# Regrouping the MoE gate/up matmul columns from four PSUM banks to three, with the matching SiLU and product steps

A Trainium2 kernel in raw Bass, reviewed for correctness before it was run.

## The reference

~~~python
import math
import jax
import jax.numpy as jnp
from jax import lax
import numpy as np
D_MODEL = 1024
BATCH = 1
SEQ = 512
DEPTH = 2
DEC_BATCH = 8
DEC_SEQ = 8
PAST_LEN = 1024
PAGE_SIZE = 128
HEAD_DIM = 64
GLA_HEADS = D_MODEL // 256
GLA_DV = 64
GLA_DK = 32
GLA_RANK = 16
GLA_TAU = 16.0
HGRN_HEADS = D_MODEL // 256
HGRN_DK = 64
HGRN_DV = 64
ATT_HEADS = D_MODEL // 128
DILATED_GROUPS = ((128, 1), (512, 4), (2048, 16))
WINDOW_MAX = 2048
ROT_DIM = HEAD_DIM // 4
ROPE_THETA = 500000.0
CHUNK = 64
D_FF = 2816
N_EXPERTS = 8
TOP_K = 2
D_FF_EXPERT = 1408
EPS = 1e-6
MIX_WIDTH = GLA_HEADS * GLA_DV + HGRN_HEADS * HGRN_DV + ATT_HEADS * HEAD_DIM
IN_SPLITS = (
    GLA_HEADS * GLA_DK,
    GLA_HEADS * GLA_DK,
    GLA_HEADS * GLA_DV,
    GLA_RANK,
    GLA_HEADS * GLA_DV,
    HGRN_HEADS * HGRN_DK,
    HGRN_HEADS * HGRN_DK,
    HGRN_HEADS * HGRN_DV,
    HGRN_HEADS * HGRN_DV,
    ATT_HEADS * HEAD_DIM,
    ATT_HEADS * HEAD_DIM,
    ATT_HEADS * HEAD_DIM,
)
N_IN = sum(IN_SPLITS)
N_DENSE = (DEPTH + 1) // 2
N_MOE = DEPTH // 2
kernel_name = 'hymba_gla_hgrn2_dilated_decoder_step'
def rmsnorm(x, g):
    xf = x.astype(jnp.float32)
    y = xf * lax.rsqrt(jnp.mean(xf * xf, axis=-1, keepdims=True) + EPS)
    return (y * g.astype(jnp.float32)).astype(x.dtype)
def rope_partial(x, pos):
    half = ROT_DIM // 2
    inv_freq = ROPE_THETA ** (-jnp.arange(0, ROT_DIM, 2, dtype=jnp.float32) / ROT_DIM)
    ang = pos.astype(jnp.float32)[:, None] * inv_freq[None, :]
    cos = jnp.cos(ang)[None, :, None, :]
    sin = jnp.sin(ang)[None, :, None, :]
    xf = x.astype(jnp.float32)
    x1, x2, rest = xf[..., :half], xf[..., half:ROT_DIM], xf[..., ROT_DIM:]
    return jnp.concatenate([x1 * cos - x2 * sin, x2 * cos + x1 * sin, rest], axis=-1).astype(x.dtype)
def gated_linear_chunked(q, k, v, log_a, s0, chunk):
    B, L, H, K = q.shape
    V = v.shape[-1]
    n = L // chunk
    def blocks(t):
        return t.astype(jnp.float32).reshape(B, n, chunk, H, t.shape[-1]).transpose(1, 0, 2, 3, 4)
    causal = jnp.tril(jnp.ones((chunk, chunk), dtype=bool))[None, :, :, None, None]
    def step(S, inp):
        qc, kc, vc, gc = inp
        b = jnp.cumsum(gc, axis=1)
        decay = jnp.exp(jnp.where(causal, b[:, :, None] - b[:, None, :], -jnp.inf))
        A = jnp.einsum('btshk,bshk->btsh', decay * qc[:, :, None], kc)
        o = (jnp.einsum('btsh,bshv->bthv', A, vc)
             + jnp.einsum('bthk,bhkv->bthv', qc * jnp.exp(b), S))
        b_last = b[:, -1]
        S = (jnp.exp(b_last)[..., None] * S
             + jnp.einsum('bshk,bshv->bhkv', kc * jnp.exp(b_last[:, None] - b), vc))
        return S, o
    S, o = lax.scan(step, s0.astype(jnp.float32), (blocks(q), blocks(k), blocks(v), blocks(log_a)))
    o = o.transpose(1, 0, 2, 3, 4).reshape(B, L, H, V)
    return o, S
def combine_dilations(parts):
    m_all = jnp.stack([p[0] for p in parts])
    m_top = jnp.max(m_all, axis=0)
    w = jnp.exp(m_all - m_top)
    den = jnp.sum(w * jnp.stack([p[1] for p in parts]), axis=0)
    num = jnp.sum(w[..., None] * jnp.stack([p[2] for p in parts]), axis=0)
    return num / den[..., None]
def dilated_attention_prompt(q, k, v):
    B, S, H, Dh = q.shape
    scale = Dh ** -0.5
    parts = []
    for window, dil in DILATED_GROUPS:
        band = window // dil
        L = S // dil
        nb = -(-L // band)
        Lp = nb * band
        def residues(t):
            t = t.reshape(B, L, dil, H, Dh).transpose(0, 2, 1, 3, 4)
            t = jnp.pad(t, ((0, 0), (0, 0), (0, Lp - L), (0, 0), (0, 0)))
            return t.reshape(B, dil, nb, band, H, Dh)
        def with_prev(t):
            prev = jnp.concatenate([jnp.zeros_like(t[:, :, :1]), t[:, :, :-1]], axis=2)
            return jnp.concatenate([prev, t], axis=3)
        qr = residues(q)
        kk = with_prev(residues(k))
        vv = with_prev(residues(v))
        s = jnp.einsum('brnqhd,brnkhd->brnhqk', qr, kk).astype(jnp.float32) * scale
        qi = jnp.arange(band)[:, None]
        ki = jnp.arange(2 * band)[None, :]
        rel = band + qi - ki
        valid = ((rel >= 0) & (rel <= band))[None] & ((jnp.arange(nb)[:, None, None] > 0) | (ki >= band)[None])
        s = jnp.where(valid[:, None], s, -jnp.inf)
        m = jnp.max(s, axis=-1)
        p = jnp.exp(s - m[..., None])
        den = jnp.sum(p, axis=-1)
        num = jnp.einsum('brnhqk,brnkhd->brnqhd', p, vv.astype(jnp.float32))
        def back(t):
            t = t.reshape((B, dil, Lp) + t.shape[4:])[:, :, :L]
            t = jnp.moveaxis(t, 1, 2)
            return t.reshape((B, S) + t.shape[3:])
        parts.append((back(jnp.moveaxis(m, 3, 4)), back(jnp.moveaxis(den, 3, 4)), back(num)))
    return combine_dilations(parts)
def dilated_attention_sample(q, k, v, kbuf, vbuf):
    B, T, H, Dh = q.shape
    buf = kbuf.shape[1]
    scale = Dh ** -0.5
    kc = jnp.concatenate([kbuf.astype(k.dtype), k], axis=1)
    vc = jnp.concatenate([vbuf.astype(v.dtype), v], axis=1)
    parts = []
    for window, dil in DILATED_GROUPS:
        band = window // dil
        idx = buf + jnp.arange(T)[:, None] - dil * jnp.arange(band + 1)[None, :]
        valid = idx >= 0
        idx = jnp.maximum(idx, 0)
        kg = kc[:, idx]
        vg = vc[:, idx]
        s = jnp.einsum('bthd,btkhd->bthk', q, kg).astype(jnp.float32) * scale
        s = jnp.where(valid[None, :, None, :], s, -jnp.inf)
        m = jnp.max(s, axis=-1)
        p = jnp.exp(s - m[..., None])
        parts.append((m, jnp.sum(p, axis=-1), jnp.einsum('bthk,btkhd->bthd', p, vg.astype(jnp.float32))))
    return combine_dilations(parts), kc[:, T:], vc[:, T:]
def token_mixers(h, pos, s_gla0, s_hgrn0, kbuf, vbuf, w_in, gla_w_gate_up, gla_b_gate, gla_norm_g,
                 lower_bound, hgrn_norm_g, q_norm_g, k_norm_g):
    B, L, _ = h.shape
    f32 = jnp.float32
    proj = h @ w_in
    offsets = [int(o) for o in np.cumsum(IN_SPLITS)[:-1]]
    (a_q, a_k, a_v, a_lr, a_g, b_q, b_f, b_i, b_g, c_q, c_k, c_v) = jnp.split(proj, offsets, axis=-1)
    def heads(t, n):
        return t.reshape(B, L, n, -1)
    chunk = CHUNK if L % CHUNK == 0 else L
    log_alpha = jax.nn.log_sigmoid((a_lr @ gla_w_gate_up + gla_b_gate).astype(f32)) / GLA_TAU
    o_a, s_gla = gated_linear_chunked(heads(a_q, GLA_HEADS).astype(f32) * GLA_DK ** -0.5,
                                      heads(a_k, GLA_HEADS), heads(a_v, GLA_HEADS),
                                      heads(log_alpha, GLA_HEADS), s_gla0, chunk)
    o_a = rmsnorm(o_a, gla_norm_g) * jax.nn.silu(heads(a_g, GLA_HEADS).astype(f32))
    lb = lower_bound.astype(f32)
    z = b_f.astype(f32)
    log_f = jnp.log(lb + (1.0 - lb) * jax.nn.sigmoid(z))
    key = (1.0 - lb) * jax.nn.sigmoid(-z)
    o_b, s_hgrn = gated_linear_chunked(heads(jax.nn.silu(b_q.astype(f32)), HGRN_HEADS),
                                       heads(key, HGRN_HEADS), heads(b_i, HGRN_HEADS),
                                       heads(log_f, HGRN_HEADS), s_hgrn0, chunk)
    o_b = rmsnorm(o_b, hgrn_norm_g) * jax.nn.silu(heads(b_g, HGRN_HEADS).astype(f32))
    q = rope_partial(rmsnorm(heads(c_q, ATT_HEADS), q_norm_g), pos)
    k = rope_partial(rmsnorm(heads(c_k, ATT_HEADS), k_norm_g), pos)
    v = heads(c_v, ATT_HEADS)
    if kbuf is None:
        o_c = dilated_attention_prompt(q, k, v)
        keep = min(WINDOW_MAX, L)
        k_new, v_new = k[:, L - keep:], v[:, L - keep:]
    else:
        o_c, k_new, v_new = dilated_attention_sample(q, k, v, kbuf, vbuf)
    mixed = jnp.concatenate([o_a.reshape(B, L, -1), o_b.reshape(B, L, -1), o_c.reshape(B, L, -1)],
                            axis=-1).astype(h.dtype)
    return mixed, s_gla.astype(s_gla0.dtype), s_hgrn.astype(s_hgrn0.dtype), k_new, v_new
def swiglu(h, w_gate, w_up, w_down):
    return (jax.nn.silu(h @ w_gate) * (h @ w_up)) @ w_down
def moe_swiglu(h, w_router, w_gate, w_up, w_down):
    logits = (h @ w_router).astype(jnp.float32)
    top_v, top_i = lax.top_k(logits, TOP_K)
    gates = jax.nn.softmax(top_v, axis=-1)
    combine_w = jnp.sum(jax.nn.one_hot(top_i, N_EXPERTS, dtype=jnp.float32) * gates[..., None], axis=-2)
    out = jnp.zeros(h.shape, jnp.float32)
    for e in range(N_EXPERTS):
        out = out + combine_w[..., e:e + 1] * swiglu(h, w_gate[e], w_up[e], w_down[e]).astype(jnp.float32)
    return out.astype(h.dtype)
def setup_inputs(seed: int = 0) -> dict:
    key = jax.random.key(seed)
    ks = jax.random.split(key, 24)
    buf = min(WINDOW_MAX, PAST_LEN)
    def nrm(k, shape, scale):
        return jax.random.normal(k, shape, jnp.float32) * scale
    return {
        'x_prompt': nrm(ks[0], (BATCH, SEQ, D_MODEL), 1.0),
        'x_sample': nrm(ks[1], (DEC_BATCH, DEC_SEQ, D_MODEL), 1.0),
        'state_gla': nrm(ks[2], (DEPTH, DEC_BATCH, GLA_HEADS, GLA_DK, GLA_DV), 0.5),
        'state_hgrn': nrm(ks[3], (DEPTH, DEC_BATCH, HGRN_HEADS, HGRN_DK, HGRN_DV), 0.5),
        'cache_k_win': nrm(ks[4], (DEPTH, DEC_BATCH, buf, ATT_HEADS, HEAD_DIM), 1.0),
        'cache_v_win': nrm(ks[5], (DEPTH, DEC_BATCH, buf, ATT_HEADS, HEAD_DIM), 1.0),
        'norm_mix_g': 1.0 + nrm(ks[6], (DEPTH, D_MODEL), 0.02),
        'w_in': nrm(ks[7], (DEPTH, D_MODEL, N_IN), D_MODEL ** -0.5),
        'gla_w_gate_up': nrm(ks[8], (DEPTH, GLA_RANK, GLA_HEADS * GLA_DK), GLA_RANK ** -0.5),
        'gla_b_gate': nrm(ks[9], (DEPTH, GLA_HEADS * GLA_DK), 0.1),
        'gla_norm_g': 1.0 + nrm(ks[10], (DEPTH, GLA_DV), 0.02),
        'hgrn_lb_logits': nrm(ks[11], (DEPTH, HGRN_HEADS * HGRN_DK), 0.5),
        'hgrn_norm_g': 1.0 + nrm(ks[12], (DEPTH, HGRN_DV), 0.02),
        'attn_q_norm_g': 1.0 + nrm(ks[13], (DEPTH, HEAD_DIM), 0.02),
        'attn_k_norm_g': 1.0 + nrm(ks[14], (DEPTH, HEAD_DIM), 0.02),
        'w_out': nrm(ks[15], (DEPTH, MIX_WIDTH, D_MODEL), MIX_WIDTH ** -0.5),
        'norm_ffn_g': 1.0 + nrm(ks[16], (DEPTH, D_MODEL), 0.02),
        'ffn_w_gate': nrm(ks[17], (N_DENSE, D_MODEL, D_FF), D_MODEL ** -0.5),
        'ffn_w_up': nrm(ks[18], (N_DENSE, D_MODEL, D_FF), D_MODEL ** -0.5),
        'ffn_w_down': nrm(ks[19], (N_DENSE, D_FF, D_MODEL), D_FF ** -0.5),
        'moe_w_router': nrm(ks[20], (N_MOE, D_MODEL, N_EXPERTS), D_MODEL ** -0.5),
        'moe_w_gate': nrm(ks[21], (N_MOE, N_EXPERTS, D_MODEL, D_FF_EXPERT), D_MODEL ** -0.5),
        'moe_w_up': nrm(ks[22], (N_MOE, N_EXPERTS, D_MODEL, D_FF_EXPERT), D_MODEL ** -0.5),
        'moe_w_down': nrm(ks[23], (N_MOE, N_EXPERTS, D_FF_EXPERT, D_MODEL), D_FF_EXPERT ** -0.5),
    }
def reference(x_prompt, x_sample, state_gla, state_hgrn, cache_k_win, cache_v_win, norm_mix_g, w_in,
              gla_w_gate_up, gla_b_gate, gla_norm_g, hgrn_lb_logits, hgrn_norm_g, attn_q_norm_g,
              attn_k_norm_g, w_out, norm_ffn_g, ffn_w_gate, ffn_w_up, ffn_w_down, moe_w_router,
              moe_w_gate, moe_w_up, moe_w_down):
    lb_w = jax.nn.softmax(hgrn_lb_logits.astype(jnp.float32), axis=0)
    lower_bounds = jnp.cumsum(lb_w, axis=0) - lb_w[0]
    b_p, l_p = x_prompt.shape[0], x_prompt.shape[1]
    pos_p = jnp.arange(l_p, dtype=jnp.int32)
    pos_s = PAST_LEN + jnp.arange(x_sample.shape[1], dtype=jnp.int32)
    zero_gla = jnp.zeros((b_p, GLA_HEADS, GLA_DK, GLA_DV), x_prompt.dtype)
    zero_hgrn = jnp.zeros((b_p, HGRN_HEADS, HGRN_DK, HGRN_DV), x_prompt.dtype)
    xp, xs = x_prompt, x_sample
    gla_p, hgrn_p, kw_p, vw_p = [], [], [], []
    gla_s, hgrn_s, kw_s, vw_s = [], [], [], []
    for layer in range(DEPTH):
        mix_w = (w_in[layer], gla_w_gate_up[layer], gla_b_gate[layer], gla_norm_g[layer],
                 lower_bounds[layer], hgrn_norm_g[layer], attn_q_norm_g[layer], attn_k_norm_g[layer])
        mixed, sg, sh, kw, vw = token_mixers(rmsnorm(xp, norm_mix_g[layer]), pos_p, zero_gla, zero_hgrn,
                                             None, None, *mix_w)
        xp = xp + mixed @ w_out[layer]
        gla_p.append(sg)
        hgrn_p.append(sh)
        kw_p.append(kw)
        vw_p.append(vw)
        mixed, sg, sh, kw, vw = token_mixers(rmsnorm(xs, norm_mix_g[layer]), pos_s, state_gla[layer],
                                             state_hgrn[layer], cache_k_win[layer], cache_v_win[layer], *mix_w)
        xs = xs + mixed @ w_out[layer]
        gla_s.append(sg)
        hgrn_s.append(sh)
        kw_s.append(kw)
        vw_s.append(vw)
        j = layer // 2
        if layer % 2 == 0:
            xp = xp + swiglu(rmsnorm(xp, norm_ffn_g[layer]), ffn_w_gate[j], ffn_w_up[j], ffn_w_down[j])
            xs = xs + swiglu(rmsnorm(xs, norm_ffn_g[layer]), ffn_w_gate[j], ffn_w_up[j], ffn_w_down[j])
        else:
            xp = xp + moe_swiglu(rmsnorm(xp, norm_ffn_g[layer]), moe_w_router[j], moe_w_gate[j], moe_w_up[j], moe_w_down[j])
            xs = xs + moe_swiglu(rmsnorm(xs, norm_ffn_g[layer]), moe_w_router[j], moe_w_gate[j], moe_w_up[j], moe_w_down[j])
    return (xp, xs, jnp.stack(gla_p), jnp.stack(hgrn_p), jnp.stack(kw_p), jnp.stack(vw_p),
            jnp.stack(gla_s), jnp.stack(hgrn_s), jnp.stack(kw_s), jnp.stack(vw_s))
_drawn_inputs = setup_inputs
def setup_inputs(seed=0):
    import zlib
    import numpy as np
    out = dict(_drawn_inputs(seed))
    spreads = {}
    factors = {'hgrn_norm_g': 2.97, 'attn_q_norm_g': 3.314, 'attn_k_norm_g': 2.849}
    for name, (base, spread) in spreads.items():
        noise = np.random.default_rng([zlib.crc32(name.encode()), seed]).standard_normal(out[name].shape)
        drawn = base * np.exp(spread * noise) if base else spread * noise
        out[name] = jnp.asarray(drawn.astype(out[name].dtype))
    for name, factor in factors.items():
        out[name] = (out[name] * factor).astype(out[name].dtype)
    return out
~~~

## The kernel before

This version passed the check below.

Parts that the change does not touch are left out, as marked.

~~~python
from contextlib import ExitStack
import numpy as np
import concourse.bass as bass
from concourse import mybir
F32 = mybir.dt.float32
F32R = mybir.dt.float32r
U32 = mybir.dt.uint32
ALU = mybir.AluOpType
ACT = mybir.ActivationFunctionType
AX = mybir.AxisListType
P = 128
D_MODEL, SEQ, DEPTH, NB, DEC, PAST = 1024, 512, 2, 8, 8, 1024
NS = NB * DEC
T = SEQ + NS
HALF = T // 2
KC = D_MODEL // P
TT = SEQ // P
EPS = 1e-6
HEADS_A = HEADS_B = 4
DK_A, DK_B, DV, DH = 32, 64, 64, 64
AH = 8
GROUPS = ((128, 1), (512, 4), (2048, 16))
RANK = 16
FE = 11
EXPERTS = (2, 8)
BLK = 16
NBLK = P // BLK
SUB = 4
R = 6
SLOT = FE * P
JOBS = [("lr", 0), ("bf", 0), ("bq", 1), ("aq", 0), ("bf", 1), ("gu", 0), ("bq", 0), ("ak", 0)]
# ... lines 32 to 40 left out
JOBS.append(("g", 3))
NJ = len(JOBS)
JOB_AT = {j: n for n, j in enumerate(JOBS)}
HAS_W = [k not in ("gu", "s", "r") for k, _ in JOBS]
HAS_ACT = [k in ("bf", "bq", "g", "c", "s") for k, _ in JOBS]
HAS_DVE = [k not in ("c", "bq", "g") for k, _ in JOBS]
ACT_N = np.cumsum(HAS_ACT).tolist()
DVE_N = np.cumsum(HAS_DVE).tolist()
NFEAT = sum(HAS_W)
NV = 8
U_IN = NV + NFEAT
U_OUT = KC
U_EXP = 2 * FE + KC
RING0 = [0, U_IN + U_OUT + EXPERTS[0] * U_EXP]
NVU = NV - 2
UD0 = [0, NVU + U_OUT + EXPERTS[0] * U_EXP]
UD_ITEMS = UD0[1] + NVU + U_OUT
PF0 = [0, U_OUT + EXPERTS[0] * KC]
ITEMS = ([("eb", 0), ("kd", 0), ("qt", 0)] + [("kt", i) for i in range(1, NBLK)]
         + [("sj", 0), ("h8", 0), ("h4", 0)] + [("pj", j) for j in range(SUB)])
NI = len(ITEMS)
FIRST, REST = ITEMS[:2 + NBLK], ITEMS[2 + NBLK:]
EARLY = 5
SOON = 3
N_ROW = 1 + SUB
ITEM_AT = {x: n for n, x in enumerate(ITEMS)}
CAP = 160
N_EXP = 8
PER_EXP = -(-T // CAP)
MAX_ITEMS = N_EXP + 2 * T // CAP
CAP2 = CAP - P
CH = FE * P // 4
HID = 2 * CH
TURNED = (range(0, HID // P), range(HID // P, FE))
U_FIRST = 2 * KC + len(TURNED[0])
U_BODY = 2 * KC + FE
NR = 9
NW = 3
assert U_BODY % NR == 0 and U_FIRST % NW == 0 and (U_BODY - U_FIRST) % R == 0
UNIT_WIDTH = [4 * CH] * KC + [D_MODEL] * len(TURNED[1]) + [4 * CH] * KC + [D_MODEL] * len(TURNED[0])
FIRST_WIDTH = UNIT_WIDTH[0:KC] + UNIT_WIDTH[KC + len(TURNED[1]):]
NSPLIT = 3
AHEAD = 2
assert U_EXP % NSPLIT == 0
CT = 3
CT_HEADS = (4, 2, 2)
CONSTS = [("ones", P), ("lnc", SEQ), ("smask", PAST), ("smask_new", NB * NS), ("cos", T), ("sin", T), ("mask16", P),
          ("mask8", NS), ("ident", P), ("bones", P),
          ("rot", P), ("reset", T), ("maskb", NB), ("riota", 8), ("before", P), ("slots", MAX_ITEMS), ("tokens", TT + 1), ("heads4", 4), ("heads2", 2),
          ("to_row", P + BLK - 1), ("of_row16", P), ("of_row8", NS)]
COFF, _o = {}, 0
for _n, _w in CONSTS:
    COFF[_n] = (_o, _w)
    _o += _w
NCONST = _o
VECS = [("g_mix", KC), ("g_ffn", KC), ("b_gate", 1), ("g_gla", 1), ("g_hgrn", 1), ("g_q", 1), ("g_k", 1)]
VOFF, _o = {}, 0
for _n, _w in VECS:
    VOFF[_n] = (_o, _w)
    _o += _w
NVEC = _o
def multiplicity(dist):
    n = np.zeros(dist.shape, np.float64)
    for window, dil in GROUPS:
        n += (dist >= 0) & (dist <= window) & (dist % dil == 0)
    return n
def log_mult(dist, valid):
    n = np.where(valid, multiplicity(dist), 0)
    return np.where(n > 0, np.log(np.maximum(n, 1)), -1e30).astype(np.float32)
def shape_constants():
# ... lines 111 to 125 left out
    pos = np.concatenate([np.arange(SEQ), np.tile(PAST + np.arange(DEC), NB)]).astype(np.float32)
# ... lines 127 to 162 left out
def build(nc, d):
    ctx = ExitStack()
    with ctx:
        def sb(name, cols):
            return ctx.enter_context(nc.sbuf_tensor(name, [P, cols], F32))
        def sem(name):
            return ctx.enter_context(nc.semaphore(name))
        def tiles(ap, n):
            return ap.rearrange("p (n t) -> p n t", n=n)
        X = tiles(sb("residual", KC * T), KC)
        ring = tiles(sb("weight_ring", R * SLOT), R)
        C = sb("constants", NCONST)
        const = {n: C[:, o:o + w] for n, (o, w) in COFF.items()}
        VEC = sb("vectors", DEPTH * NVEC)
        LB = sb("lower_bounds", 32)
        WU = sb("gla_gate_up", DEPTH * P)
        SM = sb("small", 64 + CT * 12)
        item_tab = ctx.enter_context(nc.sbuf_tensor("item_table", [1, MAX_ITEMS + 2], mybir.dt.int32))
        N_LIN, N_SCR = 13 * T, 12736
        N_PROJ = 7 * T
        with ExitStack() as over:
            over.enter_context(nc.sbuf_tensor("below_proj_1", [P, (TT + 1) * D_MODEL + N_LIN], F32))
            Ph = tiles(over.enter_context(nc.sbuf_tensor("proj_in_hi", [P, KC * T], F32R)), KC)
            over.enter_context(nc.sbuf_tensor("below_proj_2", [P, 8 * T + N_PROJ], F32))
            Pl = tiles(over.enter_context(nc.sbuf_tensor("proj_in_lo", [P, KC * T], F32R)), KC)
            Uh, Ul = (tiles(over.enter_context(nc.sbuf_tensor(n, [P, 2 * 1024], F32R)), 2) for n in ("proj_weights_hi", "proj_weights_lo"))
        with ExitStack() as over:
            Hh, Hl = (tiles(over.enter_context(nc.sbuf_tensor(n, [P, KC * T], F32R)), KC) for n in ("ffn_in_hi", "ffn_in_lo"))
            hidh, hidl = (tiles(over.enter_context(nc.sbuf_tensor(n, [P, FE * T], F32R)), FE) for n in ("hidden_hi", "hidden_lo"))
            ft = tiles(over.enter_context(nc.sbuf_tensor("ffn_temps", [P, 4 * T], F32)), 4)
            Wh, Wl = (tiles(over.enter_context(nc.sbuf_tensor(n, [P, NSPLIT * SLOT], F32R)), NSPLIT) for n in ("weights_hi", "weights_lo"))
        with ExitStack() as over:
            over.enter_context(nc.sbuf_tensor("below_expert_1", [P, (TT + 1) * D_MODEL + N_LIN + KC * T + 64], F32))
            HTh, HTl = (tiles(over.enter_context(nc.sbuf_tensor(n, [P, FE * P], F32R)), FE) for n in ("hidden_turned_hi", "hidden_turned_lo"))
            over.enter_context(nc.sbuf_tensor("below_expert_2", [P, 8 * T - 64 - 2 * FE * P], F32))
            EWh, EWl = (tiles(over.enter_context(nc.sbuf_tensor(n, [P, NW * SLOT], F32R)), NW) for n in ("expert_weights_hi", "expert_weights_lo"))
            Xh, Xl = (tiles(over.enter_context(nc.sbuf_tensor(n, [P, KC * P], F32R)), KC) for n in ("item_in_hi", "item_in_lo"))
        V = tiles(sb("values", (TT + 1) * D_MODEL), TT + 1)
        LIN = sb("linear", N_LIN)
        Q, K, B = (tiles(LIN[:, i * 3 * T:(i + 1) * 3 * T], 3) for i in range(3))
        G = tiles(LIN[:, 9 * T:13 * T], 4)
        H = tiles(sb("normed_or_mixed", KC * T), KC)
        mix = H
        qk_ = sb("attn_qk", 8 * T)
        QK = tiles(qk_, 8)
        SCR = sb("scratch", N_SCR)
        def vec(L, name):
            o, w = VOFF[name]
            return VEC[:, L * NVEC + o:L * NVEC + o + w]
        def carve(base, *sizes):
            out, o = [], 0
            for s in sizes:
# ... lines 215 to 223 left out
        oml = LB[:, 4:8]
        e0, e1s, rinvs = (tiles(x, 2) for x in carve(SCR, 2 * T, 2 * T, 2 * T))
        rtmp = SCR[:, 6 * T:7 * T]
        lr_sb = G[0:RANK, 3, :]
        sq = tiles(SCR[:, 64:64 + 4 * T], 4)
        rinv = SCR[:, 5 * T:6 * T]
        (qe_, kdt_, kt_, qt, dring_, a_, kd, vbd, pring_) = carve(
            SCR, CT * T, (TT + 1) * P, (NBLK - 1) * SEQ, SEQ, 3 * T, 4 * T, T, 512, 2 * T)
        Qbd = [ring[:, i - 1, 1024:1024 + TT * 64] if i <= 5 else qt[:, (i - 6) * 256:(i - 5) * 256] for i in range(1, NBLK)]
# ... lines 233 to 237 left out
        A = tiles(a_, 4)
        Pr = tiles(pring_, 2)
        E_rows = Pr[:, 0, :]
        lent = [[(RING0[L] + U_IN + u) % R for u in range(2)] for L in range(DEPTH)]
        K4 = [[ring[:, lent[L][0], half * SEQ:half * SEQ + SEQ] for half in range(2)] for L in range(DEPTH)]
        K8, Q8, Q4 = ([ring[:, lent[L][1], a:e] for L in range(DEPTH)] for a, e in ((0, SEQ), (SEQ, SEQ + SEQ // 2), (SEQ + SEQ // 2, 2 * SEQ)))
        norm_at = [[(A[:, 2 * k, 0:SEQ], A[:, 2 * k + 1, 0:SEQ], Pr[:, k % 2, SEQ:T]) for k in ks] for ks in ((0, 1), (1,), (1,))]
        AT_BANK = ((1, 2, 3, 0), (3, 0), (3, 0))
        ATS_AT = (0, 4 * P // 2, 4 * P // 2)
        OSS_BANK = (7, 0)
        KDS_BANK = (2, 4, 4)
        S = H[:, 4:8, :].rearrange("p a t -> p (a t)")[:, 0:CT * 4 * DV].rearrange("p (c k v) -> p c k v", c=CT, k=4)
        S0 = H[:, 4:8, :].rearrange("p a t -> p (a t)")[:, 768:768 + CT * NB * DV].rearrange(
            "p (c b v) -> p c b v", c=CT, b=NB)
        (p_, pt_, *pieces) = carve(SCR, 2 * (PAST + NS), 2 * 9 * P, 2048, 2048, 2048, 2048)
        pieces += carve(LIN, 2048, 2048, 2048)
        NPC = len(pieces)
        Ps = tiles(p_, 2)
        P_AT = (0, 256, 768, 1536)
        p4 = SCR[:, 0:2560]
        pt2 = SCR[:, 2560:2560 + 1792]
        def heads_of(base, at, n):
            return base[:, at:at + 2 * P * n].rearrange("p (h t) -> p h t", h=2)
        Pp = [heads_of(p4, P_AT[i], i + 1) for i in range(TT)]
        PTp = [heads_of(pt2, 768 * (i % 2), i + 1) for i in range(TT)]
        N_STEP = TT * (AH // 2)
        PTs = tiles(pt_, 2)
        Os = LIN[:, 7168:7168 + P]
        Qs = LIN[:, 6144:7168].rearrange("p (b h q) -> p b h q", b=NB, h=4)
        sqf = tiles(LIN[:, 4096:4096 + 4 * T], 4)
        rinv_f = LIN[:, 4096 + 4 * T:4096 + 5 * T]
        H_tok = V
        x_few = tiles(SCR[:, 2 * NW * SLOT + 2 * KC * P:2 * NW * SLOT + 2 * KC * P + KC * CAP2], KC)
        ht_few = tiles(qk_[:, 64 + 2 * FE * P:64 + 2 * FE * P + FE * CAP2], FE)
        FEW_AT = 2 * P
        hid_rows = [LIN[0:w, n * FE * P:(n + 1) * FE * P] for n, w in enumerate((P, CAP - P))]
        gate_a, gate_b, gate_few = carve(LIN[:, 2 * FE * P:2 * FE * P + 3 * CH], CH, CH, CH)
        X_tok = tiles(LIN[:, 0:(TT + 1) * D_MODEL], TT + 1)
        XT = [H_tok[:, st, :] for st in range(2)]
        RW = LIN[:, 5120:5120 + 512]
        WRT = LIN[:, 7040:7104]
        LT = LIN[0:8, 5696:5696 + T]
        h_ = H.rearrange("p a t -> p (a t)")
        x_ = X.rearrange("p a t -> p (a t)")
        first_slot = (RING0[1] + U_IN + U_OUT) % R
        by_use = [ring[:, (first_slot + q) % R, :] for q in range(R)] + [x_[:, q * SLOT:q * SLOT + SLOT] for q in range(NR - R)]
        slots = [by_use[(q + U_FIRST) % NR] for q in range(NR)]
        YT = [h_[:, st * D_MODEL:(st + 1) * D_MODEL] for st in range(2)]
        slot_of = qk_[:, 0:16].bitcast(U32)
        pick_f = qk_[:, 16:16 + 4 * (TT + 1)].rearrange("p (r t c) -> p r t c", r=2, c=2)
        pick_u = qk_[:, 16:16 + 4 * (TT + 1)].bitcast(U32).rearrange("p (r t c) -> p r t c", r=2, c=2)
        got, kept = ([qk_[:, o + 2 * st:o + 2 + 2 * st].bitcast(U32) for st in range(2)] for o in (40, 48))
        put = [qk_[:, 44 + 2 * st:46 + 2 * st].bitcast(U32) for st in range(2)]
        slot_w = [qk_[:, 45 + 2 * st:46 + 2 * st] for st in range(2)]
        PART = ((0, P), (1, CAP2))
        xd = nc.dram_tensor("normed_rows", (T + CAP, D_MODEL), F32, kind="Internal").ap()
        tab = nc.dram_tensor("slot_table", ((MAX_ITEMS + 1) * CAP, 2), U32, kind="Internal").ap()
        ps = ctx.enter_context(nc.psum_tensor("ps", [P, 8, 512], F32))
        def pair(k):
            return ps[:, 2 * k:2 * k + 2, 0:HALF]
        def split(ap):
            return ap.rearrange("p (a t) -> p a t", a=2)
        router_in = sem("router_in")
        x_in, c_in, rest_in, w_land = [sem(f"x_in{i}") for i in range(4)], sem("vectors_in"), sem("consts_in"), [sem(f"weights_in{i}") for i in range(R)]
        s0_in = [sem("gla_state_in"), sem("hgrn_state_in")]
        piece_in = [sem(f"cache_piece_in{i}") for i in range(NPC)]
        stored_s, shifted = sem("states_out"), sem("caches_shifted")
        stored_kv = sem("new_kv_out")
        lb_exp, lb_ready, eps_ready, kt_zero = (sem(n) for n in ("lb_exp", "lb_ready", "eps_ready", "kt_zeroed"))
        sq_ready, sq_used, rinv_ready, h_ready = (sem(n) for n in ("sq_ready", "sq_used", "rinv_ready", "h_ready"))
# ... lines 308 to 343 left out
        ew_hi, ew_split = sem("expert_unit_hi"), sem("expert_unit_split")
        silu_ready, hid_ready, ht_ps, ht_hi, ht_ready = (sem(n) for n in (
            "gates_ready", "hidden_rows_ready", "hidden_in_psum", "hidden_rounded", "hidden_split"))
        xg_ps, xg_hi, xg_ready = sem("item_rows_turned"), sem("item_rounded"), sem("item_split")
# ... lines 348 to 391 left out
        Y_FIRST = 16 * (TT + 1 + 1)
# ... lines 393 to 396 left out
        def _(sp):
# ... lines 398 to 416 left out
            for L in range(DEPTH):
# ... lines 418 to 435 left out
                for u in range(U_OUT):
# ... lines 437 to 440 left out
                    if u == R - 1:
# ... lines 442 to 446 left out
                        sp.wait_ge(mixl_ready, 4 * (L + 1))
                        for at, (b, part) in enumerate(piece_order):
                            if at == NPC:
                                for first in range(2):
# ... lines 451 to 478 left out
            def load_unit(before, j, kind, src):
# ... lines 480 to 485 left out
                else:
                    sp.wait_ge(ew_split, n - (NR - 1))
                    sp.wait_ge(few_done, n - (NR - 1))
                w = 4 * CH if kind == "gu" else D_MODEL
                q = unit_slot(before, j)
                sp.dma_start(slots[q][:, 0:w], src.rearrange("o p c -> (o p) c")).then_inc(ew_in[q], 16)
            def gate_up_rows(before, j0, x, half):
                for k in range(KC):
                    load_unit(before, j0 + k, "gu", d["w_gu_moe"][bass.ds(x * (2 * KC) + (half * KC + k), 1)])
            def down_rows(before, j0, x, half):
                for m, f in enumerate(TURNED[half]):
                    load_unit(before, j0 + m, "dn", d["w_dn_moe"][bass.ds(x * FE + f, 1)])
            for k in range(R):
                load_unit(None, k, "gu", d["w_gu_moe"][k:k + 1])
# ... lines 500 to 509 left out
            for k in range(KC):
                load_unit(None, KC + k, "gu", d["w_gu_moe"][KC + k:KC + k + 1])
            for m, f in enumerate(TURNED[0]):
                load_unit(None, 2 * KC + m, "dn", d["w_dn_moe"][f:f + 1])
            sp.wait_ge(items_ready, 1)
            last_item = sp.value_load(item_tab[0:1, MAX_ITEMS + 1:MAX_ITEMS + 2], min_val=N_EXP - 1, max_val=MAX_ITEMS - 1)
            with sp.Fori(0, last_item) as before:
# ... lines 517 to 521 left out
                down_rows(before, 2 * KC + len(TURNED[1]), x, 0)
            for m, f in enumerate(TURNED[1]):
                g = (N_EXP - 1) * FE + f
                load_unit(last_item, m, "dn", d["w_dn_moe"][g:g + 1])
# ... lines 526 to 528 left out
        def _(pool):
            pool.wait_ge(rest_in, 16)
            for L in range(DEPTH):
# ... lines 532 to 546 left out
                def differences(ct, items, L=L):
# ... lines 548 to 550 left out
                    for kind, i in items:
# ... lines 552 to 554 left out
                        D = Dr[:, it % 3, :]
# ... lines 556 to 686 left out
        def _(act):
# ... lines 688 to 711 left out
            for L in range(DEPTH):
# ... lines 713 to 730 left out
                for n in range(10):
# ... lines 732 to 739 left out
                    nc.scalar.activation(V[0:rows, tt, half * 512:half * 512 + 512], ps[P - rows:P, n % 8, :],
                                         ACT.Copy).then_inc(v_ready, 1)
                for n, (kind, i) in enumerate(JOBS):
                    if HAS_W[n] and NV + sum(HAS_W[:n]) + 1 < U_IN:
                        hi(NV + sum(HAS_W[:n]) + 1)
# ... lines 745 to 755 left out
                    if kind in ("bf", "bq", "g"):
# ... lines 757 to 761 left out
                        else:
                            dst = Q[:, 1 + i, :] if kind == "bq" else G[:, i, :]
                            op = nc.scalar.activation(split(dst), src, ACT.Silu)
                        op.then_inc(act_job, 1)
                        if (kind, i) in (("g", 0), ("g", 3)):
# ... lines 767 to 777 left out
                def exps(ct, items, L=L):
                    for kind, i in items:
                        n = L * CT * NI + ct * NI + ITEM_AT[(kind, i)]
                        D = Dr[:, n % 3, :]
# ... lines 782 to 886 left out
                if L == 0:
# ... lines 888 to 891 left out
                    for e in range(EXPERTS[0]):
# ... lines 893 to 895 left out
                        for j in range(U_EXP):
# ... lines 897 to 899 left out
                            if j < 2 * FE and j % 2 == 0:
                                act.wait_ge(unit_done, e * U_EXP + (ud_ffn(0) + j + 1))
                                if i >= 2:
                                    act.wait_ge(prod_ready, e * FE + (i - 1))
                                nc.scalar.activation(split(ft[:, i % 2, :]), pair(j % 4), ACT.Silu).then_inc(sig_ready, 1)
                            elif j < 2 * FE:
                                act.wait_ge(prod_ready, e * FE + (i + 1))
# ... lines 907 to 910 left out
                k = 2 + 2 * (tt % 3)
                nc.scalar.activation(X_tok[0:rows, tt, :].rearrange("p (a c) -> p a c", a=2), ps[0:rows, k:k + 2, :],
                                     ACT.Copy).then_inc(xtok_ready, 1)
            act.wait_ge(stored_kv, 2 * 16 * (2 + 2 * NB))
            for tt in range(TT + 1):
                rows = P if tt < TT else NS
                act.wait_ge(htok_ps, tt + 1)
                k = 2 * (tt % 2)
                nc.scalar.activation(H_tok[0:rows, tt, :].rearrange("p (a c) -> p a c", a=2), ps[0:rows, 4 + k:6 + k, :],
                                     ACT.Copy).then_inc(htok_ready, 1)
            act.wait_ge(rexp, 1)
            nc.scalar.activation(RW[:, 80:85], RW[:, 80:85], ACT.Exp).then_inc(rexp_done, 1)
            def round_unit(before, j, w):
                slot = unit_landed(act, before, j)
                if not (before is None and j < NW):
                    act.wait_ge(unit_done, item_unit(before, j) + (UD_ITEMS - NW + 1))
                nc.scalar.activation(EWh[:, j % NW, 0:w], slot[:, 0:w], ACT.Copy).then_inc(ew_hi, 1)
            for j in range(NW):
                round_unit(None, j, FIRST_WIDTH[j])
            def copy_in(count):
                act.wait_ge(xg_ps, count)
                for b in range(2):
                    nc.scalar.activation(Xh[:, 4 * b:4 * b + 4, :], tiles(ps[:, 3 + b, :], 4), ACT.Copy).then_inc(xg_hi, 1)
                nc.scalar.activation(x_few, tiles(ps[:, 2, 0:KC * CAP2], KC), ACT.Copy).then_inc(xg_few, 1)
            def copy_out(count):
                act.wait_ge(put_ready, count + 1)
                nc.scalar.activation(YT[0].rearrange("p (a c) -> p a c", a=2), ps[:, 5:7, :], ACT.Copy, scale=slot_w[0])
                for c in range(4):
                    r = slice(32 * c, 32 * c + 32)
                    op = nc.scalar.activation(YT[1][0:CAP2, 256 * c:256 * c + 256], ps[r, 7, 0:256], ACT.Copy, scale=slot_w[1][0:CAP2])
                op.then_inc(ytok_ready, 1)
            def gates(before, j):
                act.wait_ge(unit_done, item_unit(before, j) + (UD_ITEMS + 1))
                nc.scalar.activation(gate_a, ps[:, 0, 0:CH], ACT.Silu).then_inc(silu_ready, 1)
                nc.scalar.activation(gate_b, ps[:, 1, 0:CH], ACT.Silu).then_inc(silu_ready, 1)
                nc.scalar.activation(gate_few[0:DH], ps[0:DH, 4, 0:CH], ACT.Silu).then_inc(silu_ready, 1)
            def copy_hidden(step, half):
                act.wait_ge(ht_ps, step + 1)
                f = TURNED[half]
                nc.scalar.activation(HTh[:, f[0]:f[3] + 1, :], tiles(ps[:, 0, :], 4), ACT.Copy).then_inc(ht_hi, 1)
                nc.scalar.activation(HTh[:, f[4]:f[-1] + 1, :], tiles(ps[:, 1, 0:(len(f) - 4) * P], len(f) - 4), ACT.Copy)
                nc.scalar.activation(ht_few[:, f[0]:f[-1] + 1, :], tiles(ps[:, 1, FEW_AT:FEW_AT + len(f) * CAP2], len(f)), ACT.Copy).then_inc(ht_hi, 1)
            def item(before):
                first = before is None
                i = 0 if first else before + 1
                n_units, n_prev = (U_FIRST, 0) if first else (U_BODY, len(TURNED[1]))
                gated = (KC - 1, 2 * KC + n_prev - 1)
                turned = (KC - 1 if first else KC + 1, 2 * KC + n_prev + 1)
                for j in range(n_units):
                    if j in gated:
                        gates(before, j)
                    w = (FIRST_WIDTH if first else UNIT_WIDTH) + UNIT_WIDTH
                    round_unit(before, j + NW, w[j + NW])
                    if j in turned:
                        half = turned.index(j)
                        copy_hidden(i * 2 + half, half)
                        if half:
                            copy_in(i + 2)
                    if j == KC + n_prev - 1 and not first:
                        copy_out(i)
            copy_in(1)
            act.wait_ge(y_first, Y_FIRST)
            act.wait_ge(items_ready, 1)
            last_item = act.value_load(item_tab[0:1, MAX_ITEMS + 1:MAX_ITEMS + 2], min_val=N_EXP - 1, max_val=MAX_ITEMS - 1)
            item(None)
            with act.Fori(0, last_item) as before:
                item(before)
            for m in range(len(TURNED[1])):
# ... lines 979 to 983 left out
        def _(pe):
# ... lines 985 to 988 left out
            def gemm3(out, w, r, k, kn):
                for n, (x, y) in enumerate(((w[0], r[0]), (w[0], r[1]), (w[1], r[0]))):
                    op = nc.tensor.matmul(out, x, y, start=k == 0 and n == 0, stop=k == kn - 1 and n == 2)
                return op
# ... lines 993 to 995 left out
            def split_unit(n, kn):
                L = n >= RING0[1]
# ... lines 998 to 1008 left out
            for L in range(DEPTH):
# ... lines 1010 to 1014 left out
                for half in range(2):
                    for u in range(4):
                        w = split_unit(ring_n, 2)
                        ring_n += 1
                        for kk in range(2):
# ... lines 1020 to 1022 left out
                            for tt in range(5):
# ... lines 1024 to 1027 left out
                                h = [x[:, k, t:t + P] for x in (Ph, Pl)]
                                for m, (x, y) in enumerate(((0, 0), (0, 1), (1, 0))):
                                    op = nc.tensor.matmul(ps[:, n % 8, :], h[x], w[y][:, kk, :],
                                                          start=k == 0 and m == 0, stop=k == KC - 1 and m == 2)
# ... lines 1032 to 1035 left out
                pe.wait_ge(rest_in, 16)
                for n, (kind, i) in enumerate(JOBS):
                    out = pair((n + 1) % 4)
                    if n < 4:
# ... lines 1040 to 1365 left out
            for tt in range(2, TT + 1):
                turn_rows(tt)
            pe.wait_ge(chosen, 1)
            M = RW[:, 176:216]
            nc.tensor.matmul(ps[:, 0, 0:40], const["before"], M, start=True, stop=True, skip_group_check=True)
            for t2 in range(TT + 1):
                n = TT + 1 - t2
                op = nc.tensor.matmul(ps[:, 0, t2 * 8 + 8:48].rearrange("p (n e) -> p n e", e=8), const["ones"],
                                      M[:, t2 * 8:t2 * 8 + 8].rearrange("p (o e) -> p o e", o=1).to_broadcast([P, n, 8]),
                                      start=False, stop=True, skip_group_check=True)
            op.then_inc(ranked, 1)
            def gather(count):
                pe.wait_ge(x_land, count * 32)
                for k in range(KC):
                    nc.tensor.transpose(ps[:, 3 + k // 4, k % 4 * P:k % 4 * P + P], XT[0][:, k * P:k * P + P], const["ident"])
                for k in range(KC):
                    op = nc.tensor.transpose(ps[:, 2, k * CAP2:k * CAP2 + CAP2], XT[1][0:CAP2, k * P:k * P + P], const["ident"][0:CAP2, 0:CAP2])
                op.then_inc(xg_ps, 1)
            PASSES = ((0, 0), (0, 1), (1, 0))
            def many_rows(before, j, x, outs, first, last):
                pe.wait_ge(ew_split, item_unit(before, j) + 1)
                w = [t[:, j % NW, :] for t in (EWh, EWl)]
                for o, out in outs:
                    for n, (a, b) in enumerate(PASSES):
                        op = nc.tensor.matmul(out, x[a], w[b][:, o:o + out.shape[-1]], start=first and n == 0, stop=last and n == 2)
                op.then_inc(unit_done, 1)
            def few_rows(before, j, x, out, first, last):
                w, c = unit_landed(pe, before, j), out.shape[-1]
                for m in range(4):
                    op = nc.tensor.matmul(out[32 * m:32 * m + 32], x, w[:, m * c:m * c + c], start=first, stop=last)
                op.then_inc(few_done, 1)
            def gate_up(before, j0):
                for k in range(KC):
                    many_rows(before, j0 + k, [x[:, k, :] for x in (Xh, Xl)], [(c * CH, ps[:, c, 0:CH]) for c in range(4)], k == 0, k == KC - 1)
                    if k % 4 == 1:
                        for k2 in range(k - 1, k + 3):
                            few_rows(before, j0 + k2, x_few[:, k2, :], ps[:, 4, 0:CH], k2 == 0, k2 == KC - 1)
            def down(before, j, f):
                many_rows(before, j, [x[:, f, :] for x in (HTh, HTl)], [(512 * n, ps[:, 5 + n, :]) for n in range(2)], f == 0, f == FE - 1)
            def down_few(before, j0, half):
                for m, f in enumerate(TURNED[half]):
                    few_rows(before, j0 + m, ht_few[:, f, :], ps[:, 7, 0:256], f == 0, f == FE - 1)
            def turn_hidden(step, half):
                pe.wait_ge(hid_ready, step + 1)
                for k, f in enumerate(TURNED[half]):
                    nc.tensor.transpose(ps[:, k // 4, k % 4 * P:k % 4 * P + P], hid_rows[0][:, f * P:f * P + P], const["ident"])
                for k, f in enumerate(TURNED[half]):
                    o = FEW_AT + k * CAP2
                    op = nc.tensor.transpose(ps[:, 1, o:o + CAP2], hid_rows[1][:, f * P:f * P + P], const["ident"][0:CAP2, 0:CAP2])
                op.then_inc(ht_ps, 1)
            def item(before):
                first = before is None
                i = 0 if first else before + 1
                pe.wait_ge(xg_ready, i * 2 + 2)
                pe.wait_ge(xg_few, i + 1)
                if not first:
                    pe.wait_ge(ht_ready, before * 4 + 4)
                gate_up(before, 0)
                j = KC
                if not first:
                    for m, f in enumerate(TURNED[1]):
                        if m == 2:
                            turn_hidden(i * 2, 0)
                            down_few(before, j, 1)
                        down(before, j + m, f)
                    j += len(TURNED[1])
                else:
# ... lines 1433 to 1436 left out
                if not first:
                    pe.wait_ge(ytok_ready, i)
                for m, f in enumerate(TURNED[0]):
                    if m == 2:
                        turn_hidden(i * 2 + 1, 1)
# ... lines 1442 to 1451 left out
            pe.wait_ge(ht_ready, last_item * 4 + 4)
            for m, f in enumerate(TURNED[1]):
                if m == 2:
                    down_few(last_item, 0, 1)
                down(last_item, m, f)
        @block.vector
        def _(dve):
# ... lines 1459 to 1486 left out
            for L in range(DEPTH):
# ... lines 1488 to 1501 left out
                dve.wait_ge(rest_in, 16)
                for n, (kind, i) in enumerate(JOBS):
                    if HAS_W[n] and NV + sum(HAS_W[:n]) + 1 < U_IN:
                        lo(NV + sum(HAS_W[:n]) + 1)
# ... lines 1506 to 1549 left out
                def terms(ct, items, L=L):
# ... lines 1551 to 1557 left out
                    for kind, i in items:
                        it = it0 + ITEM_AT[(kind, i)]
                        D = Dr[:, it % 3, :]
# ... lines 1561 to 1664 left out
                dve.wait_ge(mixl_ready, 4 * (L + 1))
                link(v.memset(LIN[:, 6144:7168], 0.0))
                for hb in range(2):
                    r = slice(hb * DH, hb * DH + DH)
# ... lines 1669 to 1808 left out
            link(v.tensor_tensor_scan(upto, const["ones"][:, 0:8], npass, 0.0, ALU.mult, ALU.add))
            link(v.tensor_tensor(start, upto, npass, ALU.subtract))
            link(v.tensor_scalar(start, start, float(CAP), None, ALU.mult))
            link(v.tensor_tensor(code, ps[:, 0, 0:40].rearrange("p (t e) -> p t e", e=8), over_t(start), ALU.add))
            link(v.tensor_tensor(first, first, code, ALU.mult))
            v.tensor_reduce(code1, first, AX.X, ALU.add)
            link(v.tensor_tensor(second, second, code, ALU.mult))
            link(v.tensor_reduce(code2, second, AX.X, ALU.add))
            v.tensor_copy(slot_of[:, 0:10], RW[:, 256:266]).then_inc(coded, 1)
            tab = RW[0:1, 320:320 + MAX_ITEMS * 8].rearrange("p (i e) -> p i e", e=8)
            link(v.tensor_tensor(tab, upto[0:1].rearrange("p (o e) -> p o e", o=1).to_broadcast([1, MAX_ITEMS, 8]),
                                 const["slots"][0:1, 0:MAX_ITEMS].rearrange("p (i o) -> p i o", o=1).to_broadcast([1, MAX_ITEMS, 8]), ALU.is_le))
            of_item = RW[0:1, 320 + MAX_ITEMS * 8:320 + MAX_ITEMS * 9]
            link(v.tensor_reduce(of_item, tab, AX.X, ALU.add))
            link(v.tensor_scalar(of_item, of_item, float(N_EXP - 1), None, ALU.min))
            v.tensor_copy(item_tab[0:1, 0:MAX_ITEMS], of_item)
            v.tensor_copy(item_tab[0:1, MAX_ITEMS:MAX_ITEMS + 1], upto[0:1, 7:8])
            v.tensor_scalar(item_tab[0:1, MAX_ITEMS + 1:MAX_ITEMS + 2], upto[0:1, 7:8], -1.0, None, ALU.add).then_inc(items_ready, 1)
            dve.wait_ge(coded, 1)
            for j in range(NW):
                q = unit_slot(None, j)
                dve.wait_ge(ew_hi, j + 1)
                v.tensor_tensor(EWl[:, j, :], slots[q], EWh[:, j, :], ALU.subtract).then_inc(ew_split, 1)
            dve.wait_ge(items_ready, 1)
            last_item = dve.value_load(item_tab[0:1, MAX_ITEMS + 1:MAX_ITEMS + 2], min_val=N_EXP - 1, max_val=MAX_ITEMS - 1)
            def remainder(before, j, w):
                q = unit_slot(before, j)
                dve.wait_ge(ew_hi, item_unit(before, j) + 1)
                v.tensor_tensor(EWl[:, j % NW, 0:w], slots[q][:, 0:w], EWh[:, j % NW, 0:w], ALU.subtract).then_inc(ew_split, 1)
            def hidden(step, half):
                o = half * HID
                few = hid_rows[1]
                dve.wait_ge(silu_ready, step * 3 + 1)
                v.tensor_tensor(hid_rows[0][:, o:o + CH], ps[:, 2, 0:CH], gate_a, ALU.mult)
                dve.wait_ge(silu_ready, step * 3 + 2)
                v.tensor_tensor(hid_rows[0][:, o + CH:o + HID], ps[:, 3, 0:CH], gate_b, ALU.mult)
                dve.wait_ge(silu_ready, step * 3 + 3)
                v.tensor_tensor(few[:, o:o + CH], ps[64:96, 4, 0:CH], gate_few[0:32], ALU.mult)
                v.tensor_tensor(few[:, o + CH:o + HID], ps[96:128, 4, 0:CH], gate_few[32:64], ALU.mult).then_inc(hid_ready, 1)
            def hidden_remainder(step, half):
                for b in range(2):
                    f = TURNED[half][4 * b:4 * b + 4]
                    dve.wait_ge(ht_hi, step * 2 + b + 1)
                    v.tensor_tensor(HTl[:, f[0]:f[-1] + 1, :], tiles(ps[:, b, 0:len(f) * P], len(f)), HTh[:, f[0]:f[-1] + 1, :],
                                    ALU.subtract).then_inc(ht_ready, 1)
            def in_remainder(count):
                for b in range(2):
                    dve.wait_ge(xg_hi, count * 2 + b - 1)
                    v.tensor_tensor(Xl[:, 4 * b:4 * b + 4, :], tiles(ps[:, 3 + b, :], 4), Xh[:, 4 * b:4 * b + 4, :],
                                    ALU.subtract).then_inc(xg_ready, 1)
            def item(before):
                first = before is None
                i = 0 if first else before + 1
                n_units, n_prev = (U_FIRST, 0) if first else (U_BODY, len(TURNED[1]))
                gated = (KC - 1, 2 * KC + n_prev - 1)
                turned = (KC - 1 if first else KC + 1, 2 * KC + n_prev + 1)
                for j in range(n_units):
                    if j in gated:
                        hidden(i * 2 + gated.index(j), gated.index(j))
                    w = (FIRST_WIDTH if first else UNIT_WIDTH) + UNIT_WIDTH
                    remainder(before, j + NW, w[j + NW])
                    if j in turned:
                        half = turned.index(j)
                        hidden_remainder(i * 2 + half, half)
                        if half:
                            in_remainder(i + 2)
            in_remainder(1)
            item(None)
            with dve.Fori(0, last_item) as before:
# ... lines 1878 to 1881 left out
def lay_inputs(i):
# ... lines 1883 to 1898 left out
    for L in range(DEPTH):
        a_q, a_k, a_v, a_lr, a_g, b_q, b_f, b_i, b_g, c_q, c_k, c_v = parts[L]
        wide_lr = np.concatenate([a_lr, np.zeros((D_MODEL, P - RANK), a_lr.dtype)], 1)
        by_kind = {"lr": wide_lr, "bf": b_f, "aq": a_q, "ak": a_k, "bq": b_q, "g": np.concatenate([a_g, b_g], 1),
                   "c": np.concatenate([c_q, c_k], 1)}
        feat.append(unit(np.concatenate([by_kind[kind][:, j * P:j * P + P] for (kind, j), w in zip(JOBS, HAS_W) if w], 1)))
        v = np.concatenate([a_v, b_i, c_v], 1)
        val.append(v.reshape(4, 2, P, 2, 512).transpose(3, 0, 2, 1, 4).reshape(NV, P, 1024))
# ... lines 1907 to 1910 left out
    for h in range(2):
        gates.append(i["ffn_w_gate"][0][:, h * half:(h + 1) * half])
        ups.append(i["ffn_w_up"][0][:, h * half:(h + 1) * half])
        downs.append(i["ffn_w_down"][0][h * half:(h + 1) * half])
    out["w_gu"] = np.concatenate([np.stack([unit(g), unit(u)], 1).reshape(2 * FE, P, D_MODEL) for g, u in zip(gates, ups)], 0)
    out["w_dn"] = np.concatenate([unit(w) for w in downs], 0)
    moe = np.stack([i["moe_w_gate"][0].reshape(N_EXP, KC, P, 2, HID), i["moe_w_up"][0].reshape(N_EXP, KC, P, 2, HID)], 4)
    out["w_gu_moe"] = f(moe.transpose(0, 3, 1, 2, 4, 5).reshape(N_EXP * 2 * KC, P, 2 * HID))
    out["w_dn_moe"] = f(i["moe_w_down"][0].reshape(N_EXP * FE, P, D_MODEL))
    out["w_router"] = f(i["moe_w_router"][0].reshape(KC, P, 8).transpose(1, 0, 2).reshape(P, 64))
# ... lines 1921 to 1923 left out
    for L in range(DEPTH):
        cols += [i["norm_mix_g"][L].reshape(KC, P).T, i["norm_ffn_g"][L].reshape(KC, P).T, i["gla_b_gate"][L].reshape(P, 1)]
        cols += [np.tile(i[n][L], 2).reshape(P, 1) for n in ("gla_norm_g", "hgrn_norm_g", "attn_q_norm_g", "attn_k_norm_g")]
# ... lines 1927 to 1932 left out
OUTS = {
# ... lines 1934 to 1952 left out
def kernel(**inputs):
# ... lines 1954 to 1957 left out
    d = {n: nc.dram_tensor(n, a.shape, U32 if n == "no_slots" else F32, kind="ExternalInput").ap() for n, a in arrays.items()}
    d |= {n: nc.dram_tensor(n, s, F32, kind="ExternalOutput").ap() for n, s in OUTS.items()}
# ... lines 1960 to 1963 left out
~~~

## The change

The expert gate/up product for the 128-row part of an item covers 1408 columns per half, which took four 352-column matmuls per pass. The change cuts those columns at 470 and 940, so three wider matmuls per pass fill three PSUM banks. The gates go into one contiguous buffer, `gate_many`, and the gate-times-up products are re-cut so that each reads one bank. The 32-row path, the weight layout and the semaphore counts stay as they were.

~~~diff
--- before.py
+++ after.py
@@ -70,8 +70,9 @@
 MAX_ITEMS = N_EXP + 2 * T // CAP
 CAP2 = CAP - P
 CH = FE * P // 4
 HID = 2 * CH
+CUTS = (0, 470, 940, 2 * HID)
 TURNED = (range(0, HID // P), range(HID // P, FE))
 U_FIRST = 2 * KC + len(TURNED[0])
 U_BODY = 2 * KC + FE
 NR = 9
@@ -270,9 +271,9 @@
         x_few = tiles(SCR[:, 2 * NW * SLOT + 2 * KC * P:2 * NW * SLOT + 2 * KC * P + KC * CAP2], KC)
         ht_few = tiles(qk_[:, 64 + 2 * FE * P:64 + 2 * FE * P + FE * CAP2], FE)
         FEW_AT = 2 * P
         hid_rows = [LIN[0:w, n * FE * P:(n + 1) * FE * P] for n, w in enumerate((P, CAP - P))]
-        gate_a, gate_b, gate_few = carve(LIN[:, 2 * FE * P:2 * FE * P + 3 * CH], CH, CH, CH)
+        gate_many, gate_few = carve(LIN[:, 2 * FE * P:2 * FE * P + 3 * CH], 2 * CH, CH)
         X_tok = tiles(LIN[:, 0:(TT + 1) * D_MODEL], TT + 1)
         XT = [H_tok[:, st, :] for st in range(2)]
         RW = LIN[:, 5120:5120 + 512]
         WRT = LIN[:, 7040:7104]
@@ -940,10 +941,10 @@
                     op = nc.scalar.activation(YT[1][0:CAP2, 256 * c:256 * c + 256], ps[r, 7, 0:256], ACT.Copy, scale=slot_w[1][0:CAP2])
                 op.then_inc(ytok_ready, 1)
             def gates(before, j):
                 act.wait_ge(unit_done, item_unit(before, j) + (UD_ITEMS + 1))
-                nc.scalar.activation(gate_a, ps[:, 0, 0:CH], ACT.Silu).then_inc(silu_ready, 1)
-                nc.scalar.activation(gate_b, ps[:, 1, 0:CH], ACT.Silu).then_inc(silu_ready, 1)
+                nc.scalar.activation(gate_many[:, 0:CUTS[1]], ps[:, 0, 0:CUTS[1]], ACT.Silu).then_inc(silu_ready, 1)
+                nc.scalar.activation(gate_many[:, CUTS[1]:HID], ps[:, 1, 0:HID - CUTS[1]], ACT.Silu).then_inc(silu_ready, 1)
                 nc.scalar.activation(gate_few[0:DH], ps[0:DH, 4, 0:CH], ACT.Silu).then_inc(silu_ready, 1)
             def copy_hidden(step, half):
                 act.wait_ge(ht_ps, step + 1)
                 f = TURNED[half]
@@ -1395,9 +1396,9 @@
                     op = nc.tensor.matmul(out[32 * m:32 * m + 32], x, w[:, m * c:m * c + c], start=first, stop=last)
                 op.then_inc(few_done, 1)
             def gate_up(before, j0):
                 for k in range(KC):
-                    many_rows(before, j0 + k, [x[:, k, :] for x in (Xh, Xl)], [(c * CH, ps[:, c, 0:CH]) for c in range(4)], k == 0, k == KC - 1)
+                    many_rows(before, j0 + k, [x[:, k, :] for x in (Xh, Xl)], [(o, ps[:, c, 0:e - o]) for c, (o, e) in enumerate(zip(CUTS, CUTS[1:]))], k == 0, k == KC - 1)
                     if k % 4 == 1:
                         for k2 in range(k - 1, k + 3):
                             few_rows(before, j0 + k2, x_few[:, k2, :], ps[:, 4, 0:CH], k2 == 0, k2 == KC - 1)
             def down(before, j, f):
@@ -1838,11 +1839,12 @@
             def hidden(step, half):
                 o = half * HID
                 few = hid_rows[1]
                 dve.wait_ge(silu_ready, step * 3 + 1)
-                v.tensor_tensor(hid_rows[0][:, o:o + CH], ps[:, 2, 0:CH], gate_a, ALU.mult)
+                up1 = CUTS[2] - HID
+                v.tensor_tensor(hid_rows[0][:, o:o + up1], ps[:, 1, HID - CUTS[1]:CUTS[2] - CUTS[1]], gate_many[:, 0:up1], ALU.mult)
                 dve.wait_ge(silu_ready, step * 3 + 2)
-                v.tensor_tensor(hid_rows[0][:, o + CH:o + HID], ps[:, 3, 0:CH], gate_b, ALU.mult)
+                v.tensor_tensor(hid_rows[0][:, o + up1:o + HID], ps[:, 2, 0:2 * HID - CUTS[2]], gate_many[:, up1:HID], ALU.mult)
                 dve.wait_ge(silu_ready, step * 3 + 3)
                 v.tensor_tensor(few[:, o:o + CH], ps[64:96, 4, 0:CH], gate_few[0:32], ALU.mult)
                 v.tensor_tensor(few[:, o + CH:o + HID], ps[96:128, 4, 0:CH], gate_few[32:64], ALU.mult).then_inc(hid_ready, 1)
             def hidden_remainder(step, half):
~~~

## The check

The check is the build for the chip, then a run in the instruction-level simulator with its race detector on. The run must end, and the outputs must be finite and agree with the reference within bounds. The ways it can end:

A. it passes
B. a data race: two accesses to the same memory (SBUF, PSUM or DRAM) that nothing orders, a PSUM bank conflict among them
C. a semaphore race: a wait that different increments can meet, or an increment or clear that is not ordered with a wait and can change what the wait sees
D. deadlock or hang: instructions wait on each other for ever, whether the build finds the cycle, the simulator stops, or the run times out
E. NaN or inf turns up in an output or on the way
F. wrong values: finite, but they differ from the reference by more than the check allows
G. a read of memory that was never written or still holds another tile's data, or an access out of bounds
H. the build refuses the kernel: no space, an operand or instruction that the hardware rules do not allow, or a check of the builder such as low-precision accumulation
I. the chip stops the program with an error

## The review, before the run

**Sizes.** `CH` is 352, `HID` is 704 and `CUTS` is (0, 470, 940, 1408). `lay_inputs` lays a unit out as 704 gate columns followed by 704 up columns.
- Bank 0 holds gate 0..469.
- Bank 1 holds gate 470..703 in its columns 0..233, and up 0..235 in its columns 234..469.
- Bank 2 holds up 236..703, which is 468 columns.

Every width is at most 512. All cuts are even, so operands start on 8-byte boundaries.

**Indices (safe).** The SiLUs fill `gate_many[:, 0:470]` from bank 0 and `gate_many[:, 470:704]` from `ps[:, 1, 0:234]`. In `hidden`, `up1` is 236. The first product pairs `ps[:, 1, 234:470]` with `gate_many[:, 0:236]`. The second pairs `ps[:, 2, 0:468]` with `gate_many[:, 236:704]`. Both match up with gate column for column. The first product needs only gates from the first SiLU, so its wait covers its data.

**Accumulation (safe).** Each bank has one group. `start` is on the first pass at k=0 and `stop` is on the last pass at k=7. Sharing bank 1 between gate and up stays within that single group.

**Counts (safe).** `silu_ready` still gets three increments per step against waits of `step*3+1..3`. `unit_done`, `few_done`, `ew_split` and `hid_ready` keep their counts.

**Buffer reuse (safe).**
- `carve(..., 2 * CH, CH)` takes the same 3*CH columns as before.
- `turn_hidden` waits for `hid_ready`, so PE rewrites banks 0 and 1 only after both engines have read them. This also orders the next overwrite of `gate_many`.
- A body item waits for `ht_ready` and `xg_ready` before its first `gate_up`.
- Bank 3 loses a writer, which removes hazards.
- The 32-row path keeps bank 4 and its 352-column slices.

**The doubtful place: bank 1 between ScalarE and VectorE.** ScalarE issues these in order:
1. SiLU on `ps[:, 0, 0:470]`, which raises `silu_ready` to `step*3+1`.
2. SiLU on `ps[:, 1, 0:234]`, which raises it to `step*3+2`.

VectorE executes `dve.wait_ge(silu_ready, step * 3 + 1)` and then reads `ps[:, 1, 234:470]`. That wait proves only that the bank 0 SiLU is finished. The second SiLU may be reading bank 1 at that moment, on the same 128 partitions and so in all four quadrants. No other wait on either side orders the two reads.

VectorE's earlier `remainder` may delay it past the second SiLU on some trips. That is timing, not a semaphore order.

In the old code the same wait led to a read of bank 2 while ScalarE read bank 1. The second product read bank 3 while ScalarE read bank 4. The engines were always in different banks; the re-cut broke that.

The columns are disjoint, so no byte is shared and the simulated values would be right. The Trainium skill's PSUM page nevertheless counts this as a collision. Any two engines in one bank and quadrant at once raise the error, two reads at disjoint columns included, and colliding readers mostly get wrong data. The pattern occurs in both halves of every item.

The second product is safe: it waits for `step*3+2` and reads bank 2 while ScalarE is in bank 4. Raising the first wait to `step * 3 + 2` would close the gap.

The remaining doubt is whether the detector counts an unordered pair of reads as a bank conflict, or flags it only when the simulated times overlap.

**Numerics (safe).** Each output column sums the same products in the same order.

Least trust: the first wait in `hidden`, followed by the bank 1 read.

A 0.27, B 0.63, C 0.01, D 0.01, E 0.01, F 0.02, G 0.01, H 0.03, I 0.01

Forecast: B

## The result

The version failed with a data race.

~~~text
PsumBankConflict: PSUM bank conflict (core 0): DVE READ(ps) and the earlier Activation READ(ps) both use PSUM bank 1, partitions 0-31, and nothing orders them: the earlier instruction is Activation instruction #693 and engine DVE is only synchronized with Activation instructions through #692. Two engines may not access one 2048-byte PSUM bank within the same 32-partition quadrant at the same time, reads included and whether or not their bytes overlap (here partitions 0-127 on Activation and 0-127 on DVE): the bank is one single-ported RAM per partition and the hardware does not arbitrate. On trn2 the NEFF runs to completion and NRT reports TRAINIUM_NC_ERROR_TYPE_PSUM_COLLISION (NRT_EXEC_COMPLETED_WITH_ERR, code 1004), a colliding read can return corrupted data and a colliding Activation or DVE write is mostly dropped; measured for every pairing of a PE write, an Activation read or write and a DVE read or write in one block, clean across quadrants and across banks. Order the two with a semaphore wait, or put them on different banks. (neuron-cc's scheduler fences such pairs, in a pass concourse does not run; Tile serializes the accesses to each PSUM bank.)
Prior Instruction I-3233 : ACT Activation out=[dt.float32@linear_set+3286:[[7488, 128], [1, 234]]] in=[dt.float32@ps_set+512:[[4096, 128], [1, 234]], 0, 1, 0] func=ActivationFunctionType.Silu  update:S[gates_ready]++1
Current Instruction I-15953 : DVE TensorTensor wait:S[gates_ready]>=1 out=[dt.float32@linear_set:[[7488, 128], [1, 236]]] in=[dt.float32@ps_set+746:[[4096, 128], [1, 236]], dt.float32@linear_set+2816:[[7488, 128], [1, 236]]] op=AluOpType.mult 
~~~

## The repair

A later version passed the same check. Against the failing version:

~~~diff
--- before.py
+++ after.py
@@ -1833,22 +1833,21 @@
             dve.wait_ge(items_ready, 1)
             last_item = dve.value_load(item_tab[0:1, MAX_ITEMS + 1:MAX_ITEMS + 2], min_val=N_EXP - 1, max_val=MAX_ITEMS - 1)
             def remainder(before, j, w):
                 q = unit_slot(before, j)
                 dve.wait_ge(ew_hi, item_unit(before, j) + 1)
                 v.tensor_tensor(EWl[:, j % NW, 0:w], slots[q][:, 0:w], EWh[:, j % NW, 0:w], ALU.subtract).then_inc(ew_split, 1)
             def hidden(step, half):
                 o = half * HID
                 few = hid_rows[1]
-                dve.wait_ge(silu_ready, step * 3 + 1)
+                dve.wait_ge(silu_ready, step * 3 + 2)
                 up1 = CUTS[2] - HID
                 v.tensor_tensor(hid_rows[0][:, o:o + up1], ps[:, 1, HID - CUTS[1]:CUTS[2] - CUTS[1]], gate_many[:, 0:up1], ALU.mult)
-                dve.wait_ge(silu_ready, step * 3 + 2)
                 v.tensor_tensor(hid_rows[0][:, o + up1:o + HID], ps[:, 2, 0:2 * HID - CUTS[2]], gate_many[:, up1:HID], ALU.mult)
                 dve.wait_ge(silu_ready, step * 3 + 3)
                 v.tensor_tensor(few[:, o:o + CH], ps[64:96, 4, 0:CH], gate_few[0:32], ALU.mult)
                 v.tensor_tensor(few[:, o + CH:o + HID], ps[96:128, 4, 0:CH], gate_few[32:64], ALU.mult).then_inc(hid_ready, 1)
             def hidden_remainder(step, half):
                 for b in range(2):
                     f = TURNED[half][4 * b:4 * b + 4]
                     dve.wait_ge(ht_hi, step * 2 + b + 1)
                     v.tensor_tensor(HTl[:, f[0]:f[-1] + 1, :], tiles(ps[:, b, 0:len(f) * P], len(f)), HTh[:, f[0]:f[-1] + 1, :],
~~~

## Why

**The fault.** The re-cut put gate columns and up columns into the same PSUM bank but left a wait sized for separate banks. With `CUTS` = (0, 470, 940, 1408) and `HID` = 704, bank 1 holds gate 470..703 in its columns 0..233 and up 0..235 in its columns 234..469. ScalarE reads the first part and VectorE reads the second.

ScalarE issues three SiLUs in `gates`, the first two for the 128-row part. The first reads `ps[:, 0, 0:CUTS[1]]`, and its `then_inc(silu_ready, 1)` is the first increment of the step. The second reads `ps[:, 1, 0:HID - CUTS[1]]` and gives the second increment.

In `hidden`, VectorE passes `dve.wait_ge(silu_ready, step * 3 + 1)` and then reads `ps[:, 1, HID - CUTS[1]:CUTS[2] - CUTS[1]]`. That wait covers the gate data, since the product uses only `gate_many[:, 0:236]`. It does not cover the second SiLU, which may still be reading bank 1 on the same partitions.

**Matching the message.**
- The Activation reads `ps_set+512`, 234 wide: bank 1 from column 0. It writes `linear_set+3286`, which is 2816 + 470. With `2 * FE * P` = 2816, that is `gate_many[:, 470:704]`, the second SiLU.
- The TensorTensor reads `ps_set+746`, 236 wide, and 746 is 512 + 234. Its other input, `linear_set+2816`, is `gate_many[:, 0:236]`.
- Its wait is `S[gates_ready]>=1`, so `step` is 0: the first half of the item before the loop.
- The tool says VectorE is synchronized with Activation "through #692" and the conflicting read is #693, one instruction too late.

The bytes are disjoint. The report concerns the bank, which the tool describes as "one single-ported RAM per partition".

In the previous version the same wait released a read of bank 2 while ScalarE could be reading bank 1. The second wait released a read of bank 3 while ScalarE could be reading bank 4. The two engines were in different banks at each step.

**The repair.** The line that cures it is `dve.wait_ge(silu_ready, step * 3 + 2)`, now ahead of the first product. The count reaches that value only when the second SiLU has completed, so both ScalarE reads of banks 0 and 1 precede VectorE's read of bank 1. ScalarE's next PSUM read in `gates` is in bank 4, while the two products use banks 1 and 2.

This is a real ordering of the two engines, not a way around the check. It holds for every step, because the count is taken from `step`.

The deleted second wait had the same value and sat between the two products, so it had become redundant. Its removal has nothing to do with the cure. The layout, `CUTS` and the matmuls are unchanged.

**Not settled.** The message shows a missing order. It does not show that the two reads overlapped in simulated time. One report is printed, for step 0, so the later halves and trips of the failing version were not shown to conflict, though the same lines serve them. What the longer wait costs in time is not shown.

## On a chip

Yes, wherever the two reads meet in time. The tool message and the Trainium skill's "PSUM — Partial Sum Buffer" page both say that ScalarE and VectorE reads of one bank and quadrant collide even at disjoint columns: the run ends with status 1004 and colliding reads can return wrong data. Whether the two reads overlap on a given run depends on timing, which nothing shown settles.

## The review in hindsight

The review was right, and it named the exact pair. The deciding step was to list which bank each engine occupies after each increment, not only which data each wait protects: "That wait proves only that the bank 0 SiLU is finished." The comparison with the old banks (2 against 1, then 3 against 4) showed why an unchanged wait had become unsafe.

It also proposed the change that the repair makes: "Raising the first wait to `step * 3 + 2` would close the gap." The doubt it left open was whether the detector reports unordered pairs of reads or only pairs that overlap in time. The message gives the missing order as its ground, in the words "nothing orders them".

Under "Counts (safe)" the `silu_ready` waits are passed as matching in number, and under "Indices (safe)" the first wait is said to cover its data. Both are true, but neither is the property that failed, which the review takes up in its section on the doubtful place.

## What to carry to other kernels

When a change repacks matmul outputs into fewer PSUM banks, list again for every consumer which bank each engine touches between consecutive semaphore increments. A wait that still covers the data an instruction needs may no longer keep it out of a bank that another engine is reading. Unordered reads of one bank and quadrant by two engines count as a conflict even at disjoint columns, so check that each such pair of accesses is ordered, whichever engine comes first.
